# A change to a kernel

A Trainium2 kernel in Tile. Each change is traced through the code before it is run; then its result is given, and at the end why.

## The inputs

From the reference program:

~~~python
D_MODEL = 1024
BATCH = 1
SEQ = 512
DEPTH = 2
GRID_W = 64
CTX_LEN = 256
ROPE_THETA = 10000.0
NORM_EPS = 1e-6
SUBLN_EPS = 1e-5
LN_EPS = 1e-5
Q_BLOCK = 128
A_GROUPS = 8
A_WIDTH = D_MODEL // 2
A_GROUP_DIM = A_WIDTH // A_GROUPS
A_CHUNK = 128
B_HEADS = 4
B_HEAD_DIM = 64
B_V_DIM = 2 * B_HEAD_DIM
B_WIDTH = B_HEADS * B_V_DIM
B_QK = B_HEADS * 2 * B_HEAD_DIM
EVEN_IN = 3 * A_WIDTH + 2 * B_QK + 2 * B_WIDTH
EVEN_MIX = A_WIDTH + B_WIDTH
EVEN_SPLITS = (A_WIDTH, 2 * A_WIDTH, 3 * A_WIDTH, 3 * A_WIDTH + B_QK,
               3 * A_WIDTH + 2 * B_QK, 3 * A_WIDTH + 2 * B_QK + B_WIDTH)
C_HEADS = 8
C_NOPE = 128
C_ROPE = 64
C_V = 128
C_Q_RANK = 256
C_KV_RANK = 128
C_WIDTH = C_HEADS * C_V
ODD_IN = C_Q_RANK + C_KV_RANK + C_ROPE + C_WIDTH
ODD_SPLITS = (C_Q_RANK, C_Q_RANK + C_KV_RANK, C_Q_RANK + C_KV_RANK + C_ROPE)
N_EVEN = (DEPTH + 1) // 2
N_ODD = DEPTH // 2
kernel_name = 'hybrid_gmlp_diffattn_mla_prefix_dit'
F32 = jnp.float32
~~~

The reference program's inputs, by name, type and shape:

~~~text
x: float32 [1, 512, 1024]
c: float32 [1, 1024]
ctx: float32 [1, 256, 1024]
c_ctx: float32 [1024]
norm_w: float32 [2, 1024]
ada_w: float32 [2, 1024, 3072]
ada_b: float32 [2, 3072]
even_w_in: float32 [1, 1024, 3584]
a_ws: float32 [1, 8, 128, 128]
a_bs: float32 [1, 8, 128]
a_ln_w: float32 [1, 512]
a_ln_b: float32 [1, 512]
b_lq1: float32 [1, 64]
b_lk1: float32 [1, 64]
b_lq2: float32 [1, 64]
b_lk2: float32 [1, 64]
b_subln_w: float32 [1, 128]
even_w_out: float32 [1, 1024, 1024]
odd_w_in: float32 [1, 1024, 1472]
c_q_norm_w: float32 [1, 256]
c_wq_b: float32 [1, 256, 1536]
c_kv_norm_w: float32 [1, 128]
c_wkv_b: float32 [1, 128, 2048]
odd_w_out: float32 [1, 1024, 1024]
final_w: float32 [1024]
~~~

## The kernel

This version passes the check below.

~~~python
import math
from contextlib import ExitStack
import numpy as np
import concourse.bass as bass
import concourse.tile as tile
from concourse import mybir
from concourse.masks import make_identity
from concourse._compat import with_exitstack
F32 = mybir.dt.float32
F32R = mybir.dt.float32r
AF = mybir.ActivationFunctionType
ALU = mybir.AluOpType
AX = mybir.AxisListType
PSUM = bass.MemoryType.PSUM
P = 128
D = 1024
NL = 512
NC_ = 256
NT = 768
LAM_INIT = 0.8 - 0.6 * math.exp(-0.3 * 0)
ROT = [i ^ 16 for i in range(32)]
KP0, KP1 = 3, 2
C_SCALE = 192.0 ** -0.5
@with_exitstack
def tile_backbone(ctx: ExitStack, tc: tile.TileContext, a: dict, out: bass.AP):
    nc = tc.nc
    PE, ACT, DVE, POOL, SP = nc.tensor, nc.scalar, nc.vector, nc.gpsimd, nc.sync
    cst = ctx.enter_context(tc.tile_pool(name="cst", bufs=1))
    wp = ctx.enter_context(tc.tile_pool(name="wp", bufs=4))
    sp = ctx.enter_context(tc.tile_pool(name="sp", bufs=2))
    ps_mm = ctx.enter_context(tc.tile_pool(name="ps_mm", bufs=2, space=PSUM))
    ps_s = ctx.enter_context(tc.tile_pool(name="ps_s", bufs=2, space=PSUM))
    ps_t = ctx.enter_context(tc.tile_pool(name="ps_t", bufs=2, space=PSUM))
    n_ = [0]
    def nm(s):
        n_[0] += 1
        return f"{s}_{n_[0]}"
    def pool(name, side):
        return tc.alloc_tile_pool(name=name, bufs=1, side=side, reuse_waits="tile")
    def til(pl, shape, dt, tag, bufs=1):
        return pl.tile(shape, dt, tag=tag, name=nm(tag), bufs=bufs)
    def mm_ps():
        return ps_mm.tile([P, 512], F32, tag="mm", name=nm("mm"))
    def tr_ps():
        return ps_t.tile([P, 512], F32, tag="tr", name=nm("tr"))
    def small(n=8):
        return sp.tile([P, n], F32, tag=f"s{n}", name=nm("s"), bufs=12 if n == 8 else 2)
    def split(src, h, l, scale=None, eng=None):
        if scale is None:
            ACT.activation(h, src, AF.Copy)
            (eng or DVE).tensor_tensor(l, src, h.bitcast(F32), op=ALU.subtract)
        else:
            ACT.activation(h, src, AF.Copy, scale=scale)
            DVE.scalar_tensor_tensor(l, src, scale, h.bitcast(F32), op0=ALU.mult, op1=ALU.subtract)
    def silu2(dst, src):
        ACT.activation(dst, src, AF.Tanh, scale=0.5)
        DVE.scalar_tensor_tensor(dst, dst, 1.0, src, op0=ALU.add, op1=ALU.mult)
    def mm3(ps, lhs, rhs, first, last):
        (lh, ll), (rh, rl) = lhs, rhs
        PE.matmul(ps, lh, rh, start=first, stop=False)
        PE.matmul(ps, lh, rl, start=False, stop=False)
        PE.matmul(ps, ll, rh, start=False, stop=last)
    def const(name, shape):
        t = cst.tile(shape, F32, name=name + "_sb")
        SP.dma_start(t, a[name])
        return t
    cvec = const("cvec", [P, 8, 2])
    p_xt = pool("xt", "left")
    p_mix = pool("mix", "left")
    p_in = pool("in", "right")
    def load_ada(pl, ch, q, bufs):
        w = til(pl, [P, 4, 512], F32, "ada", bufs)
        SP.dma_start(w, a["ada"][ch, q].rearrange("p (k n) -> p k n", k=4))
        return w
    adaw = [[load_ada(p_in, 0, q, 5) for q in range(2)]]
    xq = []
    for j in range(4):
        t = til(p_in, [P, 6, 256], F32, "x", 4)
        SP.dma_start(t, a["x"][j])
        xq.append(t)
    adab = const("adab", [P, 2, 6, 4])
    normw = const("normw", [P, 2, 8])
    ident = cst.tile([P, P], F32, name="ident")
    make_identity(nc, ident)
    ones = cst.tile([P, 1], F32, name="ones")
    DVE.memset(ones, 1.0)
    mhalf = cst.tile([P, 32], F32, name="mhalf")
    DVE.memset(mhalf, -0.5)
    def rsqrt(dst, src, n):
        POOL.tensor_tensor(dst, src, mhalf[:, :n], op=ALU.pow)
    csil = cst.tile([P, 8, 2], F32, name="csil")
    ACT.activation(csil, cvec, AF.Silu)
    AD = cst.tile([P, 2, 6, 4, 2], F32, name="AD")
    gT = cst.tile([P, 2, 8, 2], F32, name="gT")
    def shift_of(li, kt, v):
        return AD[:, li, kt // 2, kt % 2, v:v + 1]
    def ada_acc(acc, w, kts, nv, first):
        for i, kt in enumerate(kts):
            for v in range(nv):
                if first and i == 0:
                    DVE.tensor_scalar(acc[:, v, :], w[:, i, :], csil[:, kt, v:v + 1], None, op0=ALU.mult)
                else:
                    DVE.scalar_tensor_tensor(acc[:, v, :], w[:, i, :], csil[:, kt, v:v + 1], acc[:, v, :],
                                             op0=ALU.mult, op1=ALU.add)
    pick = cst.tile([P, 2, 2], F32, name="pick")
    DVE.memset(pick, 0.0)
    for v in range(2):
        DVE.memset(pick[:, v, v:v + 1], 1.0)
    def ada_finish(pl, li, j, acc, nv, w=None, kts=()):
        ps = tr_ps()
        for i, kt in enumerate(kts):
            PE.matmul(ps[:2, :], csil[:, kt, :], w[:, i, :], start=i == 0, stop=False)
        for v in range(nv):
            PE.matmul(ps[:2, :], pick[:, v, :], acc[:, v, :], start=v == 0 and not kts, stop=v == nv - 1)
        r = til(pl, [2, 512], F32, "adar", 2)
        ACT.activation(r, ps[:2, :], AF.Copy)
        ps = tr_ps()
        for b in range(4):
            PE.transpose(ps[:, 2 * b:2 * b + 2], r[:, b * P:(b + 1) * P], ident[:2, :2])
        DVE.tensor_tensor(AD[:, li, j, :, :nv], ps[:, :8].rearrange("p (b v) -> p b v", v=2)[:, :, :nv],
                          adab[:, li, j, :].unsqueeze(2).to_broadcast([P, 4, nv]), op=ALU.add)
        if j < 4:
            DVE.scalar_tensor_tensor(gT[:, li, 2 * j:2 * j + 2, :], AD[:, li, j, 2:4, :], 1.0,
                                     normw[:, li, 2 * j:2 * j + 2].unsqueeze(2).to_broadcast([P, 2, 2]),
                                     op0=ALU.add, op1=ALU.mult)
    def ada_start(j, ws):
        kp = KP0 if j == 0 else KP1
        acc = til(p_in, [P, 2, 512], F32, "acc", 2)
        ada_acc(acc, ws[0][:, kp:, :], range(kp, 4), 2, True)
        ada_acc(acc, ws[1], range(4, 8), 2, False)
        ada_finish(p_in, 0, j, acc, 2, ws[0], range(kp))
    def ada_later(li, j, nv):
        acc = til(p_ad, [P, 2, 512], F32, "acc")
        for q in range(4):
            w = til(p_ad, [P, 2, 512], F32, "ada", 3)
            SP.dma_start(w, a["ada"][6 * li + j, q // 2].rearrange("p (k n) -> p k n", k=4)[:, 2 * (q % 2):2 * (q % 2) + 2])
            ada_acc(acc, w, (2 * q, 2 * q + 1), nv, q == 0)
        ada_finish(p_ad, li, j, acc, nv)
    def gate_rows(g, li, v):
        for j in range(2):
            ps = tr_ps()
            for b in range(4):
                PE.transpose(ps[:, b * P:(b + 1) * P], AD[:, li, 4 + j, b, v:v + 1].to_broadcast([P, P]), ident)
            DVE.tensor_scalar(g[:, j * 512:(j + 1) * 512], ps, 0.5, None, op0=ALU.mult)
    def ssq_quarter(xt, acc, j, t0, n):
        for t in range(t0, t0 + n):
            jk = sp.tile([P, 256], F32, tag="junk", name=nm("junk"))
            ACT.activation(jk, xt[:, t, :], AF.Square, accum_out=acc[:, t * 4 + j:t * 4 + j + 1])
    def rstd_of(acc, t0, n):
        s = small(8)
        DVE.tensor_reduce(s[:, :n], acc[:, t0 * 4:(t0 + n) * 4].rearrange("p (t j) -> p t j", j=4), axis=AX.X, op=ALU.add)
        r = small(8)
        DVE.tensor_scalar(s[:, :n], s[:, :n], 1.0 / D, 1e-6, op0=ALU.mult, op1=ALU.add)
        rsqrt(r[:, :n], s[:, :n], n)
        return r
    def rows_of(pl, r, n):
        rb = til(pl, [P, n * P], F32, f"rb{n}")
        ps = tr_ps()
        for t in range(n):
            PE.transpose(ps[:, t * P:(t + 1) * P], r[:, t:t + 1].to_broadcast([P, P]), ident)
        DVE.tensor_copy(rb, ps[:, :n * P])
        return rb
    def modulate(pl, li, xt, j, rb, xh, xl, v):
        t0, n = ((0, 4), (4, 2))[v]
        cols = slice(t0 * P, (t0 + n) * P)
        for i in range(2):
            kt = 2 * j + i
            ps = tr_ps()
            for t in range(n):
                PE.transpose(ps[:, t * P:(t + 1) * P], xt[:, t0 + t, i * P:(i + 1) * P], ident)
            m = til(pl, [P, NL], F32, "xm", 2)[:, :n * P]
            DVE.scalar_tensor_tensor(m, ps[:, :n * P], gT[:, li, kt, v:v + 1], rb, op0=ALU.mult, op1=ALU.mult)
            ACT.activation(xh[:, i, cols], m, AF.Identity, bias=shift_of(li, kt, v), scale=1.0)
            DVE.scalar_tensor_tensor(xl[:, i, cols], m, shift_of(li, kt, v), xh[:, i, cols].bitcast(F32),
                                     op0=ALU.add, op1=ALU.subtract)
    def load_w(src, pl=None, nb=0, eng=POOL, tags=("wo", "wo")):
        raw = wp.tile([P, 1024], F32, tag="raw", name=nm("wr"), bufs=2)
        SP.dma_start(raw, src)
        if pl is None:
            h, l = (wp.tile([P, 1024], F32R, tag="w" + s, name=nm("w" + s)) for s in "hl")
        else:
            h, l = (til(pl, [P, 1024], F32R, t, nb) for t in tags)
        split(raw, h, l, eng=eng)
        return h, l
    def load_w256(srcs, pl=None, nb=0, eng=POOL):
        return [[x.rearrange("p (k n) -> p k n", k=4) for x in load_w(s, pl, nb, eng)] for s in srcs]
    def proj_tok(XT, w, pairs, evac):
        for p in pairs:
            ps = mm_ps().rearrange("p (i n) -> p i n", i=2)
            for i in range(2):
                t = 2 * p + i
                for kt in range(8):
                    XH, XL = XT[kt // 2]
                    s = (slice(None), kt % 2, slice(t * P, (t + 1) * P))
                    wh, wl = w[kt // 4]
                    mm3(ps[:, i, :], (XH[s], XL[s]), (wh[:, kt % 4, :], wl[:, kt % 4, :]), kt == 0, kt == 7)
            evac(p, ps)
    def proj_feat(XT, w, spans):
        h, l = (x.rearrange("p (k n) -> p k n", k=8) for x in w)
        res = []
        for t0, n in spans:
            ps = mm_ps()
            for kt in range(8):
                XH, XL = XT[kt // 2]
                s = (slice(None), kt % 2, slice(t0, t0 + n))
                mm3(ps[:, :n], (h[:, kt, :], l[:, kt, :]), (XH[s], XL[s]), kt == 0, kt == 7)
            res.append(ps[:, :n])
        return res
    SPANS = ((0, NL), (NL, NC_))
    def rope(pl, raw, dst):
        sh = til(pl, [P, NL], F32, "sh")
        DVE.stream_shuffle(sh, raw, ROT)
        POOL.tensor_tensor(dst, raw, cos, op=ALU.mult)
        POOL.tensor_tensor(sh, sh, sin, op=ALU.mult)
        DVE.tensor_tensor(dst, dst, sh, op=ALU.add)
    def half(r0):
        return slice(r0, r0 + 64)
    def stack_q(pl, q, n):
        qs = til(pl, [P, 2, n], F32R, "qs", 2)
        for m in range(2):
            a_, b_ = half(64 * m), half(64 - 64 * m)
            ACT.activation(qs[a_, m, :], q[a_, :n], AF.Copy)
            DVE.tensor_tensor(qs[b_, m, :], q[a_, :n], qs[a_, m, :].bitcast(F32), op=ALU.subtract)
        return qs
    def softmax_exp(S, e, sm, col, K):
        nmx = small(8)
        v = S if K == NT else S[:, :1, :]
        w = 384 if K == NT else 256
        DVE.tensor_reduce(nmx[:, :1], v[:, :, :w], axis=AX.XY, op=ALU.max, negate=True)
        ACT.activation(e.rearrange("p (c k) -> p c k", k=w), v[:, :, :w], AF.Exp, bias=nmx[:, :1],
                       scale=1.0, accum_out=sm[:, col:col + 1])
    def s_chunks(K):
        return ((0, 0, 384), (1, 384, 384)) if K == NT else ((0, NL, 256),)
    ada_start(0, adaw[0])
    acc = small(24)
    for j in range(4):
        ssq_quarter(xq[j], acc, j, 0, 4)
        for t in (4, 5):
            jk = til(p_in, [P, 256], F32, "jk")
            DVE.scalar_tensor_tensor(jk, xq[j][:, t, :], 1.0, xq[j][:, t, :], op0=ALU.mult, op1=ALU.mult,
                                     accum_out=acc[:, t * 4 + j:t * 4 + j + 1])
    rb = [rows_of(p_in, rstd_of(acc, t0, n), n) for t0, n in ((0, 4), (4, 2))]
    wch = a["ew"]
    avb = [mm_ps() for _ in range(2)]
    for _ in range(2):
        S = ps_s.tile([P, 2, 512], F32, tag="S", name=nm("S"))
        avb += [S[:, c, :] for c in range(2)]
    XT = [tuple(til(p_xt, [P, 2, NT], F32R, f"x{s}{j}") for s in "hl") for j in range(4)]
    for j in range(4):
        xh, xl = XT[j]
        for v in range(2):
            modulate(p_in, 0, xq[j], j, rb[v], xh, xl, v)
        wh, wl = (x.rearrange("p (k n) -> p k n", k=2) for x in load_w(wch[j]))
        if j < 3:
            adaw.append([load_ada(p_in, j + 1, q, 5) for q in range(2)])
            ada_start(j + 1, adaw[j + 1])
        for t in range(6):
            for i in range(2):
                s = (slice(None), i, slice(t * P, (t + 1) * P))
                mm3(avb[t], (xh[s], xl[s]), (wh[:, i, :], wl[:, i, :]), j == 0 and i == 0, j == 3 and i == 1)
    p_in.release()
    p_a = pool("pa", "right")
    p_ad = pool("ad", "right")
    cos = const("cos", [P, NL])
    sin = const("sin", [P, NL])
    absT = const("absT", [P, 8])
    subw = const("subw", [P, 1])
    lqk = const("lqk", [P, 4, 64])
    lnwb = til(p_a, [P, 2, 512], F32, "lnwb")
    SP.dma_start(lnwb, a["lnwb"])
    DVE.tensor_scalar(subw, subw, 1.0 - LAM_INIT, None, op0=ALU.mult)
    gav = [til(p_a, [P, 512], F32, "gav", 6) for _ in range(6)]
    for t in range(6):
        ACT.activation(gav[t], avb[t], AF.Gelu)
    for j in range(2):
        ada_later(0, 4 + j, 2)
    au = [til(p_mix, [P, 6, 256], F32, "au", 2) for _ in range(2)]
    for b in range(2):
        def ev(p, ps, b=b):
            ACT.activation(au[b][:, 2 * p:2 * p + 2, :], ps, AF.Gelu)
        proj_tok(XT, load_w256(wch[4 + 2 * b:6 + 2 * b]), range(3), ev)
    vnh, vnl = (til(p_a, [P, 6, 512], F32R, "vn" + s) for s in "hl")
    mv = til(p_a, [P, 6, 2], F32, "mv")
    for t in range(6):
        st = small(8)
        DVE.bn_stats(st[:, :6], gav[t])
        DVE.bn_aggr(mv[:, t, :], st[:, :6])
    lrs = small(8)
    lva = small(8)
    DVE.tensor_scalar(lva[:, :6], mv[:, :, 1], 1e-5, None, op0=ALU.add)
    rsqrt(lrs[:, :6], lva[:, :6], 6)
    for t in range(6):
        v = gav[t]
        DVE.tensor_scalar(v, v, mv[:, t, 0:1], lrs[:, t:t + 1], op0=ALU.subtract, op1=ALU.mult)
        DVE.tensor_tensor(v, v, lnwb[:, 0, :], op=ALU.mult)
        DVE.tensor_tensor(v, v, lnwb[:, 1, :], op=ALU.add)
        split(v, vnh[:, t, :], vnl[:, t, :])
    wsh, wsl = (x.rearrange("p (g n) -> p g n", g=8) for x in load_w(a["wsT"], p_a, 2))
    for g in range(8):
        ps = mm_ps()
        o = ps[:, :384].rearrange("p (t n) -> p t n", t=6)
        s = (slice(None), slice(None), slice(g * 64, (g + 1) * 64))
        mm3(o, (wsh[:, g, :], wsl[:, g, :]), (vnh[s], vnl[s]), True, True)
        u = au[g // 4][:, :, (g % 4) * 64:(g % 4 + 1) * 64]
        DVE.scalar_tensor_tensor(u, o, absT[:, g:g + 1], u,
                                 op0=ALU.add, op1=ALU.mult)
    for j in range(4):
        ada_later(1, j, 2)
    for j in range(2):
        ada_later(1, 4 + j, 1)
    for b in range(2):
        def ev(p, ps, b=b):
            z = sp.tile([P, 2, 256], F32, tag="z", name=nm("z"))
            ACT.activation(z, ps, AF.Silu)
            POOL.tensor_tensor(au[b][:, 2 * p:2 * p + 2, :], au[b][:, 2 * p:2 * p + 2, :], z, op=ALU.mult)
        proj_tok(XT, load_w256(wch[8 + 2 * b:10 + 2 * b]), range(3), ev)
    p_ad.release()
    p_a.release()
    p_b = pool("pb", "right")
    nlam = cst.tile([P, 1], F32, name="nlam")
    lpr = sp.tile([P, 2, 64], F32, tag="junk", name="lpr")
    DVE.tensor_tensor(lpr, lqk[:, 0::2, :], lqk[:, 1::2, :], op=ALU.mult)
    lsum = small(8)
    DVE.tensor_reduce(lsum[:, :2], lpr, axis=AX.X, op=ALU.add)
    ob = []
    def diff_head(h, V):
        qr = til(p_b, [P, NT], F32, "qr", 2)
        raw = til(p_b, [P, NL], F32, "rw")
        pl, pc = proj_feat(XT, load_w(wch[16 + 2 * h]), SPANS)
        evac = ACT.activation(raw, pl, AF.Copy, scale=0.125)
        if h == 0:
            with tc.issue_after(evac.ins):
                ACT.activation(lsum[:, 2:4], lsum[:, :2], AF.Exp)
            DVE.tensor_tensor(nlam, lsum[:, 3:4], lsum[:, 2:3], op=ALU.subtract)
            DVE.tensor_scalar(nlam, nlam, -LAM_INIT, None, op0=ALU.add)
        ACT.activation(qr[:, NL:], pc, AF.Copy, scale=0.125)
        rope(p_b, raw, qr[:, :NL])
        QS = stack_q(p_b, qr, NT)
        kr = til(p_b, [P, NT], F32, "qr", 2)
        raw = til(p_b, [P, NL], F32, "rw")
        pl, pc = proj_feat(XT, load_w(wch[17 + 2 * h]), SPANS)
        ACT.activation(raw, pl, AF.Copy)
        ACT.activation(kr[:, NL:], pc, AF.Copy)
        rope(p_b, raw, kr[:, :NL])
        KS = til(p_b, [P, 2, NT], F32R, "ks", 2)
        KL = til(p_b, [P, NT], F32R, "kl", 2)
        for m in range(2):
            a_, b_ = half(64 * m), half(64 - 64 * m)
            ACT.activation(KS[a_, m, :], kr[a_, :], AF.Copy)
            ACT.activation(KS[b_, m, :], kr[a_, :], AF.Copy)
            DVE.tensor_tensor(KL[a_, :], kr[a_, :], KS[a_, m, :].bitcast(F32), op=ALU.subtract)
        rr = small(8)
        for pair in range(3):
            K = NT if pair < 2 else NC_
            kts = list(range(6)) if pair < 2 else [4, 5]
            es = []
            for i in range(2):
                qt = 2 * pair + i
                e0, e1 = (til(p_b, [P, K], F32, "e", 6) for _ in range(2))
                sm = small(8)
                for m in range(2):
                    S = ps_s.tile([P, 2, 512], F32, tag="S", name=nm("S"))
                    for c, k0, n in s_chunks(K):
                        PE.matmul(S[:, c, :n], QS[:, m, qt * P:(qt + 1) * P], KS[:, m, k0:k0 + n], start=True, stop=False)
                        PE.matmul(S[:, c, :n], QS[half(64 * m), m, qt * P:(qt + 1) * P], KL[half(64 * m), k0:k0 + n],
                                  start=False, stop=True)
                    softmax_exp(S, (e0, e1)[m], sm, m, K)
                DVE.reciprocal(rr[:, qt:qt + 1], sm[:, 0:1])
                w1 = small(8)
                DVE.reciprocal(w1[:, 0:1], sm[:, 1:2])
                DVE.scalar_tensor_tensor(w1[:, 1:2], sm[:, 0:1], nlam, w1[:, 0:1], op0=ALU.mult, op1=ALU.mult)
                DVE.scalar_tensor_tensor(e0, e1, w1[:, 1:2], e0, op0=ALU.mult, op1=ALU.add)
                es.append(e0)
            ah, al = [], []
            for j in range(len(kts) // 2):
                ps = tr_ps()
                for i in range(2):
                    for q in range(2):
                        PE.transpose(ps[:, i * 256 + q * P:i * 256 + (q + 1) * P],
                                     es[q][:, (2 * j + i) * P:(2 * j + i + 1) * P], ident)
                pv = ps.rearrange("p (i n) -> p i n", i=2)
                ah.append(til(p_b, [P, 2, 256], F32R, "ah", 4))
                al.append(til(p_b, [P, 2, 256], F32R, "al", 4))
                split(pv, ah[j], al[j])
            ps = tr_ps()
            for j, kt in enumerate(kts):
                s = (slice(None), kt, slice((h % 2) * P, (h % 2 + 1) * P))
                mm3(ps[:, :256], (V[0][s], V[1][s]), (ah[j // 2][:, j % 2, :], al[j // 2][:, j % 2, :]), j == 0, j == len(kts) - 1)
            ACT.activation(ob[h // 2][:, h % 2, pair * 256:(pair + 1) * 256], ps[:, :256], AF.Copy)
        o = ob[h // 2][:, h % 2, :]
        sq = til(p_b, [P, NT], F32, "e", 6)
        ACT.activation(sq, o, AF.Square)
        ps = tr_ps()
        for t in range(6):
            PE.matmul(ps[:, t:t + 1], sq[:, t * P:(t + 1) * P], ones, start=True, stop=True)
        r = small(8)
        rq = small(8)
        DVE.tensor_tensor(rq[:, :6], rr[:, :6], rr[:, :6], op=ALU.mult)
        DVE.scalar_tensor_tensor(r[:, :6], ps[:, :6], 1.0 / 128, rq[:, :6], op0=ALU.mult, op1=ALU.mult)
        DVE.tensor_scalar(r[:, :6], r[:, :6], 1e-5, None, op0=ALU.add)
        rsqrt(r[:, :6], r[:, :6], 6)
        DVE.tensor_tensor(r[:, :6], r[:, :6], rr[:, :6], op=ALU.mult)
        for t0, n in ((0, 4), (4, 2)):
            ps = tr_ps()
            for t in range(n):
                PE.transpose(ps[:, t * P:(t + 1) * P], r[:, t0 + t:t0 + t + 1].to_broadcast([P, P]), ident)
            s = slice(t0 * P, (t0 + n) * P)
            DVE.scalar_tensor_tensor(o[:, s], o[:, s], subw, ps[:, :n * P], op0=ALU.mult, op1=ALU.mult)
    for hp in range(2):
        V = tuple(til(p_b, [P, 6, 256], F32R, "v", 3) for _ in range(2))
        def ev(p, ps, V=V):
            split(ps, V[0][:, 2 * p:2 * p + 2, :], V[1][:, 2 * p:2 * p + 2, :])
        proj_tok(XT, load_w256(wch[12 + 2 * hp:14 + 2 * hp]), range(3), ev)
        ob.append(til(p_mix, [P, 2, NT], F32, "ob", 2))
        for h in (2 * hp, 2 * hp + 1):
            diff_head(h, V)
    p_b.release()
    p_res = pool("res", "right")
    p_mt = pool("mt", "right")
    MT = [None] * 4
    xres = []
    for hp in range(2):
        MT[2 + hp] = tuple(til(p_mt, [P, 2, NT], F32R, "mt", 8) for _ in range(2))
        for i in range(2):
            h = 2 * hp + i
            o = ob[hp][:, i, :]
            for (t0, n), ps in zip(SPANS, proj_feat(XT, load_w(wch[24 + h]), SPANS)):
                z = sp.tile([P, 512], F32, tag="z", name=nm("z"))
                silu2(z[:, :n], ps)
                POOL.tensor_tensor(o[:, t0:t0 + n], o[:, t0:t0 + n], z[:, :n], op=ALU.mult)
            split(o, MT[2 + hp][0][:, i, :], MT[2 + hp][1][:, i, :])
    for b in range(2):
        MT[b] = tuple(til(p_mt, [P, 2, NT], F32R, "mt", 8) for _ in range(2))
        for i in range(2):
            for t0, n in ((0, 4), (4, 2)):
                ps = tr_ps()
                for t in range(n):
                    PE.transpose(ps[:, t * P:(t + 1) * P], au[b][:, t0 + t, i * P:(i + 1) * P], ident)
                s = slice(t0 * P, (t0 + n) * P)
                split(ps[:, :n * P], MT[b][0][:, i, s], MT[b][1][:, i, s], scale=2.0)
    for j in range(4):
        t = til(p_res, [P, 6, 256], F32, "xr", 4)
        SP.dma_start(t, a["x"][j])
        xres.append(t)
    acc = small(24)
    p_mix.release()
    p_xt.release()
    p_wo = pool("wo", "right")
    gate0 = [til(p_wo, [P, D], F32, "gate", 2) for _ in range(2)]
    for v in range(2):
        gate_rows(gate0[v], 0, v)
    def even_out(j, w, pairs):
        def ev(p, ps):
            y = sp.tile([P, 2, 256], F32, tag="z", name=nm("y"))
            g = gate0[p // 2][:, j * 256:(j + 1) * 256].unsqueeze(1).to_broadcast([P, 2, 256])
            DVE.tensor_tensor(y, ps, g, op=ALU.mult)
            x_ = xres[j][:, 2 * p:2 * p + 2, :]
            POOL.tensor_tensor(x_, x_, y, op=ALU.add)
            ssq_quarter(xres[j], acc, j, 2 * p, 2)
        proj_tok(MT, w, pairs, ev)
    for j in range(2):
        even_out(j, load_w256(a["ewo"][2 * j:2 * j + 2], eng=DVE), range(3))
    wo = [load_w256(a["ewo"][2 * j:2 * j + 2], p_wo, 8, DVE) for j in (2, 3)]
    for j in (2, 3):
        even_out(j, wo[j - 2], range(2))
    p_xt = pool("xt1", "left")
    p_n = pool("n1", "left")
    XT = [tuple(til(p_xt, [P, 2, NT], F32R, f"x{s}{j}") for s in "hl") for j in range(4)]
    wod = []
    for c in range(4):
        raw = wp.tile([P, 2, 448], F32, tag="raw", name=nm("wr"), bufs=2)
        SP.dma_start(raw, a["owa"][c].rearrange("p (k n) -> p k n", n=448))
        h, l = (wp.tile([P, 2, 448], F32R, tag="w" + s, name=nm("w" + s)) for s in "hl")
        split(raw, h, l, eng=POOL)
        wod.append((h, l))
    for v, (t0, n) in enumerate(((0, 4), (4, 2))):
        if v == 1:
            for j in (2, 3):
                even_out(j, wo[j - 2], range(2, 3))
        rb = rows_of(p_n, rstd_of(acc, t0, n), n)
        for j in range(4):
            modulate(p_n, 1, xres[j], j, rb, *XT[j], v)
    p_n.release()
    p_wo.release()
    p_mt.release()
    p_ol = pool("ol", "right")
    p_r = pool("r1", "left")
    cqw = const("cqw", [P, 2])
    ckw = const("ckw", [P, 1])
    cr = til(p_r, [P, 6, 448], F32, "cr")
    krt = til(p_r, [P, NT], F32, "krt")
    Vp = tuple(til(p_ol, [P, 6, P], F32R, f"vp{s}") for s in "hl")
    Kp = tuple(til(p_ol, [P, NT], F32R, f"kp{s}") for s in "hl")
    KR = tuple(til(p_ol, [P, NT], F32R, f"kr{s}") for s in "hl")
    CQ = [tuple(til(p_ol, [P, NL], F32R, f"cq{s}{i}") for s in "hl") for i in range(2)]
    def low_rank(t0, n, c0, banks):
        for kt in range(8):
            XH, XL = XT[kt // 2]
            wh, wl = wod[kt // 2]
            for t in range(n):
                s = (slice(None), kt % 2, slice((t0 + t) * P, (t0 + t + 1) * P))
                mm3(banks[t][:, c0:448], (XH[s], XL[s]), (wh[:, kt % 2, c0:], wl[:, kt % 2, c0:]), kt == 0, kt == 7)
        cut = 0 if c0 == 0 else 256
        cq, ckv, kr = cr[:, :, :256], cr[:, :, 256:384], cr[:, :, 384:448]
        st = small(8)
        for t in range(n):
            DVE.tensor_copy(cr[:, t0 + t, cut:], banks[t][:, cut:448])
            jk = sp.tile([P, 256], F32, tag="junk", name=nm("junk"))
            ACT.activation(jk[:, :P], ckv[:, t0 + t, :], AF.Square, accum_out=st[:, t:t + 1])
            if c0 == 0:
                jk = sp.tile([P, 256], F32, tag="junk", name=nm("junk"))
                ACT.activation(jk, cq[:, t, :], AF.Square, accum_out=st[:, n + t:n + t + 1])
        m = 2 * n if c0 == 0 else n
        DVE.tensor_scalar(st[:, :n], st[:, :n], 1.0 / 128, 1e-6, op0=ALU.mult, op1=ALU.add)
        if c0 == 0:
            DVE.tensor_scalar(st[:, n:m], st[:, n:m], 1.0 / 256, 1e-6, op0=ALU.mult, op1=ALU.add)
        rsqrt(st[:, :m], st[:, :m], m)
        for t in range(n):
            DVE.tensor_scalar(ckv[:, t0 + t, :], ckv[:, t0 + t, :], st[:, t:t + 1], None, op0=ALU.mult)
        if c0 == 0:
            for t in range(n):
                DVE.tensor_scalar(cq[:, t, :], cq[:, t, :], st[:, n + t:n + t + 1], C_SCALE, op0=ALU.mult, op1=ALU.mult)
            for i in range(2):
                ps = tr_ps()
                for t in range(4):
                    PE.transpose(ps[:, t * P:(t + 1) * P], cq[:, t, i * P:(i + 1) * P], ident)
                split(ps, CQ[i][0], CQ[i][1], scale=cqw[:, i:i + 1])
        split(ckv[:, t0:t0 + n, :], Vp[0][:, t0:t0 + n, :], Vp[1][:, t0:t0 + n, :])
        s = slice(t0 * P, (t0 + n) * P)
        ps = tr_ps()
        for t in range(n):
            PE.transpose(ps[:, t * P:(t + 1) * P], ckv[:, t0 + t, :], ident)
        split(ps[:, :n * P], Kp[0][:, s], Kp[1][:, s], scale=ckw)
        ps = tr_ps()
        for t in range(n):
            PE.transpose(ps[:64, t * P:(t + 1) * P], kr[:, t0 + t, :], ident)
        ACT.activation(krt[:64, s], ps[:64, :n * P], AF.Copy)
        DVE.tensor_copy(krt[64:, s], ps[:64, :n * P])
        if c0 == 0:
            krr = til(p_r, [P, NL], F32, "krr")
            rope(p_r, krt[:, s], krr)
            split(krr, KR[0][:, s], KR[1][:, s])
        else:
            split(krt[:, s], KR[0][:, s], KR[1][:, s])
    S = [ps_s.tile([P, 2, 512], F32, tag="S", name=nm("S")) for _ in range(2)]
    low_rank(0, 4, 0, [s_[:, c, :] for s_ in S for c in range(2)])
    low_rank(4, 2, 192, [mm_ps(), mm_ps()])
    zT = []
    def head_gates(hs):
        for h in hs:
            if h % 2 == 0:
                zT.append(til(p_ol, [P, 2, NL], F32, "zT", 4))
            w = load_w(a["owz"][h], p_ol, 2, eng=DVE, tags=(("qs", "qs"), ("qn", "qn"))[h]) if h < 2 else load_w(a["owz"][h], eng=DVE)
            (ps,) = proj_feat(XT, w, SPANS[:1])
            silu2(zT[h // 2][:, h % 2, :], ps)
    head_gates(range(2))
    wqT = [til(p_ol, [P, 4, 256], F32, "zT", 4) for _ in range(2)]
    for i in range(2):
        SP.dma_start(wqT[i], a["wqT"][i].rearrange("p (h n) -> p h n", h=4))
    wkT = til(p_ol, [P, 8, P], F32, "zT", 4)
    SP.dma_start(wkT, a["wkT"].rearrange("p (h n) -> p h n", h=8))
    WQ = []
    for i in range(2):
        WQ.append(tuple(til(p_ol, [P, 8, P], F32R, f"wqk{s}{i}") for s in "hl"))
        for hq in range(2):
            ps = mm_ps()
            for k in range(4):
                h = 4 * hq + k
                PE.matmul(ps[:, k * P:(k + 1) * P], wqT[h // 4][:, h % 4, i * P:(i + 1) * P], wkT[:, h, :],
                          start=True, stop=True)
            pv = ps.rearrange("p (k n) -> p k n", k=4)
            split(pv, WQ[i][0][:, 4 * hq:4 * hq + 4, :], WQ[i][1][:, 4 * hq:4 * hq + 4, :])
    p_r.release()
    head_gates(range(2, 6))
    wv = tuple(x.rearrange("p (h n) -> p h n", h=8) for x in load_w(a["wv"], eng=DVE))
    wqr = tuple(x.rearrange("p (k n) -> p k n", k=2) for x in load_w(a["wqr"], eng=DVE))
    def rope_queries(hp):
        ps = mm_ps()
        for i in range(2):
            s = (slice(None), i, slice(hp * P, (hp + 1) * P))
            mm3(ps, (wqr[0][s], wqr[1][s]), CQ[i], i == 0, i == 1)
        raw = til(sp, [P, NL], F32, "z", 2)
        ACT.activation(raw, ps, AF.Copy)
        qrt = til(p_ol, [P, NL], F32, "qr")
        rope(p_ol, raw, qrt)
        return stack_q(p_ol, qrt, NL)
    def latent_queries(h):
        ps = mm_ps()
        for i in range(2):
            mm3(ps, (WQ[i][0][:, h, :], WQ[i][1][:, h, :]), CQ[i], i == 0, i == 1)
        QN = til(p_ol, [P, 2, NL], F32R, "qn", 2)
        split(ps, QN[:, 0, :], QN[:, 1, :])
        return QN
    QRs = [rope_queries(0)]
    QNs = [latent_queries(0)]
    head_gates((6, 7))
    p_xt.release()
    p_mc = pool("mc", "left")
    p_c2 = pool("pc2", "left")
    MC = [tuple(til(p_mc, [P, 2, NL], F32R, "mc", 8) for _ in range(2)) for _ in range(4)]
    for h in range(8):
        m = h % 2
        if m == 0 and h < 6:
            QRs.append(rope_queries(h // 2 + 1))
        if h < 7:
            QNs.append(latent_queries(h + 1))
        QR, QN = QRs[h // 2], QNs[h]
        osp = til(p_c2, [P, 2, NL], F32R, "op", 1)
        for pair in range(2):
            es = []
            for q in range(2):
                qs = slice((2 * pair + q) * P, (2 * pair + q + 1) * P)
                S = ps_s.tile([P, 2, 512], F32, tag="S", name=nm("S"))
                for c, k0, n in s_chunks(NT):
                    ks = slice(k0, k0 + n)
                    o = S[:, c, :n]
                    PE.matmul(o, QR[:, m, qs], KR[0][:, ks], start=True, stop=False)
                    PE.matmul(o, QR[half(64 * m), m, qs], KR[1][half(64 * m), ks], start=False, stop=False)
                    mm3(o, (QN[:, 0, qs], QN[:, 1, qs]), (Kp[0][:, ks], Kp[1][:, ks]), False, True)
                e = til(p_c2, [P, NT], F32, "e", 5)
                sm = small(8)
                softmax_exp(S, e, sm, 0, NT)
                r = small(8)
                DVE.reciprocal(r[:, :1], sm[:, :1])
                ACT.activation(e, e, AF.Copy, scale=r[:, :1])
                es.append(e)
            ah, al = [], []
            for j in range(3):
                ps = tr_ps()
                for i in range(2):
                    for q in range(2):
                        PE.transpose(ps[:, i * 256 + q * P:i * 256 + (q + 1) * P],
                                     es[q][:, (2 * j + i) * P:(2 * j + i + 1) * P], ident)
                pv = ps.rearrange("p (i n) -> p i n", i=2)
                ah.append(til(p_c2, [P, 2, 256], F32R, "ah", 4))
                al.append(til(p_c2, [P, 2, 256], F32R, "al", 4))
                split(pv, ah[j], al[j])
            ps = tr_ps()
            for kt in range(6):
                mm3(ps[:, :256], (Vp[0][:, kt, :], Vp[1][:, kt, :]), (ah[kt // 2][:, kt % 2, :], al[kt // 2][:, kt % 2, :]), kt == 0, kt == 5)
            s = slice(pair * 256, (pair + 1) * 256)
            split(ps[:, :256], osp[:, 0, s], osp[:, 1, s], scale=ckw)
        ps = tr_ps()
        mm3(ps, (wv[0][:, h, :], wv[1][:, h, :]), (osp[:, 0, :], osp[:, 1, :]), True, True)
        y = sp.tile([P, 512], F32, tag="z", name=nm("y"))
        DVE.tensor_tensor(y, ps, zT[h // 2][:, h % 2, :], op=ALU.mult)
        split(y, MC[h // 2][0][:, h % 2, :NL], MC[h // 2][1][:, h % 2, :NL])
    p_c2.release()
    p_ol.release()
    p_wo = pool("wo1", "right")
    gate1, finw = (til(p_wo, [P, D], F32, "gate", 2) for _ in range(2))
    gate_rows(gate1, 1, 0)
    SP.dma_start(finw, a["finw"])
    acc = small(24)
    yt = [til(p_wo, [P, D], F32, "yt", 4) for _ in range(4)]
    def odd_out(j, w, ts):
        c = slice(j * 256, (j + 1) * 256)
        for t in ts:
            ps = mm_ps()[:, :256]
            for h in range(8):
                MH, ML = MC[h // 2]
                s = (slice(None), h % 2, slice(t * P, (t + 1) * P))
                wh, wl = w[h // 4]
                mm3(ps, (MH[s], ML[s]), (wh[:, h % 4, :], wl[:, h % 4, :]), h == 0, h == 7)
            x_ = xres[j][:, t, :]
            y = sp.tile([P, 256], F32, tag="z", name=nm("y"))
            DVE.tensor_tensor(y, ps, gate1[:, c], op=ALU.mult)
            DVE.tensor_tensor(x_, x_, y, op=ALU.add)
            jk = sp.tile([P, 256], F32, tag="junk", name=nm("junk"))
            ACT.activation(jk, x_, AF.Square, accum_out=acc[:, t * 4 + j:t * 4 + j + 1])
            (POOL if j < 2 else DVE).tensor_tensor(yt[t][:, c], x_, finw[:, c], op=ALU.mult)
    odd_out(0, load_w256(a["owo"][0:2]), range(4))
    wo = [load_w256(a["owo"][2 * j:2 * j + 2], p_wo, 12, DVE) for j in range(1, 4)]
    odd_out(1, wo[0], range(4))
    for t in range(4):
        for j in (2, 3):
            odd_out(j, wo[j - 1], (t,))
        rs = rstd_of(acc, t, 1)
        DVE.tensor_scalar(yt[t][:, :640], yt[t][:, :640], rs[:, :1], None, op0=ALU.mult)
        ACT.activation(yt[t][:, 640:], yt[t][:, 640:], AF.Copy, scale=rs[:, :1])
        SP.dma_start(out[t * P:(t + 1) * P, :], yt[t])
    p_wo.release()
    p_mc.release()
    p_res.release()
def _rope_tables():
    inv = np.float32(10000.0) ** (-np.arange(0, 32, 2, dtype=np.float32) / np.float32(32))
    tok = np.arange(NL)
    ang_r = (tok // 64).astype(np.float32)[:, None] * inv[None, :]
    ang_c = (tok % 64).astype(np.float32)[:, None] * inv[None, :]
    ang = np.concatenate([ang_r, ang_r, ang_c, ang_c], axis=-1)
    sign = np.where((np.arange(64) % 32) < 16, -1.0, 1.0).astype(np.float32)
    cos, sin = np.cos(ang).astype(np.float32), np.sin(ang).astype(np.float32) * sign
    return np.ascontiguousarray(np.tile(cos.T, (2, 1))), np.ascontiguousarray(np.tile(sin.T, (2, 1)))
def _chunks(w, cols, nk):
    K, N = w.shape
    v = w.reshape(K // (P * nk), nk, P, N // cols, cols)
    return v.transpose(3, 0, 2, 1, 4).reshape(-1, P, nk * cols)
def _layout(i):
    A = {k: np.asarray(v) for k, v in i.items()}
    r = {}
    x = np.concatenate([A["x"][0], A["ctx"][0]], 0)
    r["x"] = x.reshape(6, P, 4, 256).transpose(2, 1, 0, 3)
    c = np.stack([A["c"][0], A["c_ctx"]], 0)
    r["cvec"] = c.reshape(2, 8, P).transpose(2, 1, 0)
    r["normw"] = A["norm_w"].reshape(2, 8, P).transpose(2, 0, 1)
    ada, adab = [], []
    for li in range(2):
        for j in range(4):
            cols = np.r_[j * 256:(j + 1) * 256, D + j * 256:D + (j + 1) * 256]
            ada.append(_chunks(A["ada_w"][li][:, cols], 512, 4))
            adab.append(A["ada_b"][li][cols])
        for j in range(2):
            cols = slice(2 * D + j * 512, 2 * D + (j + 1) * 512)
            ada.append(_chunks(A["ada_w"][li][:, cols], 512, 4))
            adab.append(A["ada_b"][li][cols])
    r["ada"] = np.stack(ada)
    r["adab"] = np.stack(adab).reshape(2, 6, 4, P).transpose(3, 0, 1, 2)
    r["cos"], r["sin"] = _rope_tables()
    r["absT"] = A["a_bs"][0].T
    r["subw"] = A["b_subln_w"][0][:, None]
    lqk = np.stack([A["b_lq1"][0], A["b_lk1"][0], A["b_lq2"][0], A["b_lk2"][0]])
    r["lqk"] = np.broadcast_to(lqk, (P, 4, 64))
    r["lnwb"] = np.broadcast_to(np.stack([A["a_ln_w"][0], A["a_ln_b"][0]]), (P, 2, 512))
    w = A["even_w_in"][0]
    au, av, az = w[:, :512], w[:, 512:1024], w[:, 1024:1536]
    bq, bk, bv, bz = w[:, 1536:2048], w[:, 2048:2560], w[:, 2560:3072], w[:, 3072:]
    qk = np.stack([_chunks(bq, 128, 8), _chunks(bk, 128, 8)], 1).reshape(8, P, 1024)
    r["ew"] = np.concatenate([_chunks(av, 512, 2), _chunks(au, 256, 4), _chunks(az, 256, 4), _chunks(bv, 256, 4),
                              qk, _chunks(bz, 128, 8)])
    r["wsT"] = A["a_ws"][0].transpose(2, 0, 1).reshape(P, 1024)
    r["ewo"] = _chunks(A["even_w_out"][0], 256, 4)
    o = A["odd_w_in"][0]
    owa = o[:, :448].reshape(8, P, 448).transpose(1, 0, 2)
    r["owa"] = owa.reshape(P, 4, 896).transpose(1, 0, 2)
    r["owz"] = _chunks(o[:, 448:], 128, 8)
    wq = A["c_wq_b"][0].reshape(256, 8, 192)
    r["wqT"] = wq[:, :, :128].transpose(2, 1, 0).reshape(P, 2, 1024).transpose(1, 0, 2)
    r["wqr"] = wq[:, :, 128:].reshape(2, P, 512).transpose(1, 0, 2).reshape(P, 1024)
    wkv = A["c_wkv_b"][0].reshape(128, 8, 256)
    r["wkT"] = wkv[:, :, :128].transpose(2, 1, 0).reshape(P, 1024)
    r["wv"] = wkv[:, :, 128:].reshape(P, 1024)
    r["cqw"] = A["c_q_norm_w"][0].reshape(2, P).T
    r["ckw"] = A["c_kv_norm_w"][0][:, None]
    r["owo"] = _chunks(A["odd_w_out"][0], 256, 4)
    r["finw"] = np.broadcast_to(A["final_w"], (P, D))
    return {k: np.ascontiguousarray(v, dtype=np.float32) for k, v in r.items()}
def kernel(**inputs):
    import concourse.bacc as bacc
    from concourse.bass_utils import run_bass_kernel_spmd
    arrays = _layout(inputs)
    nc = bacc.Bacc("TRN2", target_bir_lowering=False, num_devices=1, dynamic_dma_scratch_size=1024)
    aps = {k: nc.dram_tensor("in_" + k, v.shape, F32, kind="ExternalInput").ap() for k, v in arrays.items()}
    out = nc.dram_tensor("out_dram", (NL, D), F32, kind="ExternalOutput").ap()
    with tile.TileContext(nc) as tc:
        tile_backbone(tc, aps, out)
    r = run_bass_kernel_spmd(nc, [{"in_" + k: v for k, v in arrays.items()}], core_ids=[0])
    return np.asarray(r.results[0]["out_dram"]).reshape(1, NL, D)
~~~

## The check

Each version is built for the chip and then run in the instruction-level simulator with its race detector on. The run must end, and the outputs must be finite and agree with the reference within bounds. A version can fail by a data race, a semaphore race, a deadlock, NaN or inf, wrong values, a read of memory that it has not written, or a refusal by the build. The simulator fills memory that was never written with NaN and refuses most reads of bytes that still belong to an earlier tile. Tile gives a tile its slot at its first write; tiles of one tag take their slots in the order in which the code first writes them, while other ready work may be reordered; a deadlock over slots is found when the kernel is built.

## Change 1, to the kernel above

~~~diff
--- before.py
+++ after.py
@@ -19,14 +19,14 @@
 NT = 768
 LAM_INIT = 0.8 - 0.6 * math.exp(-0.3 * 0)
 ROT = [i ^ 16 for i in range(32)]
-KP0, KP1 = 3, 2
+KP0, KP1 = 4,2
 C_SCALE = 192.0 ** -0.5
 @with_exitstack
 def tile_backbone(ctx: ExitStack, tc: tile.TileContext, a: dict, out: bass.AP):
     nc = tc.nc
     PE, ACT, DVE, POOL, SP = nc.tensor, nc.scalar, nc.vector, nc.gpsimd, nc.sync
     cst = ctx.enter_context(tc.tile_pool(name="cst", bufs=1))
-    wp = ctx.enter_context(tc.tile_pool(name="wp", bufs=4))
+    wp = ctx.enter_context(tc.tile_pool(name="wp", bufs=3))
     sp = ctx.enter_context(tc.tile_pool(name="sp", bufs=2))
     ps_mm = ctx.enter_context(tc.tile_pool(name="ps_mm", bufs=2, space=PSUM))
     ps_s = ctx.enter_context(tc.tile_pool(name="ps_s", bufs=2, space=PSUM))
@@ -65,6 +65,7 @@
         SP.dma_start(t, a[name])
         return t
     cvec = const("cvec", [P, 8, 2])
+    p_bg = pool("bg", "left")
     p_xt = pool("xt", "left")
     p_mix = pool("mix", "left")
     p_in = pool("in", "right")
@@ -73,13 +74,21 @@
         SP.dma_start(w, a["ada"][ch, q].rearrange("p (k n) -> p k n", k=4))
         return w
     adaw = [[load_ada(p_in, 0, q, 5) for q in range(2)]]
-    xq = []
-    for j in range(4):
-        t = til(p_in, [P, 6, 256], F32, "x", 4)
-        SP.dma_start(t, a["x"][j])
-        xq.append(t)
     adab = const("adab", [P, 2, 6, 4])
     normw = const("normw", [P, 2, 8])
+    xq = [til(p_in, [P, 6, 256], F32, "x", 4) for _ in range(4)]
+    def load_x(t0, n):
+        for j in range(4):
+            SP.dma_start(xq[j][:, t0:t0 + n, :], a["x"][j][:, t0:t0 + n, :])
+    def load_raw(src):
+        raw = wp.tile([P, 1024], F32, tag="raw", name=nm("wr"), bufs=2)
+        SP.dma_start(raw, src)
+        return raw
+    load_x(0, 4)
+    wch = a["ew"]
+    w0 = load_raw(wch[0])
+    adaw.append([load_ada(p_in, 1, q, 5) for q in range(2)])
+    load_x(4, 2)
     ident = cst.tile([P, P], F32, name="ident")
     make_identity(nc, ident)
     ones = cst.tile([P, 1], F32, name="ones")
@@ -112,8 +121,11 @@
             PE.matmul(ps[:2, :], csil[:, kt, :], w[:, i, :], start=i == 0, stop=False)
         for v in range(nv):
             PE.matmul(ps[:2, :], pick[:, v, :], acc[:, v, :], start=v == 0 and not kts, stop=v == nv - 1)
-        r = til(pl, [2, 512], F32, "adar", 2)
-        ACT.activation(r, ps[:2, :], AF.Copy)
+        r = sp.tile([P, 512], F32, tag="z", name=nm("adar"))[:2, :]
+        if kts and j == 0:
+            DVE.tensor_copy(r, ps[:2, :])
+        else:
+            ACT.activation(r, ps[:2, :], AF.Copy)
         ps = tr_ps()
         for b in range(4):
             PE.transpose(ps[:, 2 * b:2 * b + 2], r[:, b * P:(b + 1) * P], ident[:2, :2])
@@ -129,13 +141,21 @@
         ada_acc(acc, ws[0][:, kp:, :], range(kp, 4), 2, True)
         ada_acc(acc, ws[1], range(4, 8), 2, False)
         ada_finish(p_in, 0, j, acc, 2, ws[0], range(kp))
-    def ada_later(li, j, nv):
-        acc = til(p_ad, [P, 2, 512], F32, "acc")
-        for q in range(4):
-            w = til(p_ad, [P, 2, 512], F32, "ada", 3)
-            SP.dma_start(w, a["ada"][6 * li + j, q // 2].rearrange("p (k n) -> p k n", k=4)[:, 2 * (q % 2):2 * (q % 2) + 2])
-            ada_acc(acc, w, (2 * q, 2 * q + 1), nv, q == 0)
-        ada_finish(p_ad, li, j, acc, nv)
+    def ada_chunks():
+        for li, j, nv in [(0, 4, 2), (0, 5, 2)] + [(1, j, 2) for j in range(4)] + [(1, 4, 1), (1, 5, 1)]:
+            acc = til(p_bg, [P, 2, 512], F32, "acc")
+            for kt in range(8):
+                w = til(p_bg, [P, 1, 512], F32, "ada", 3)
+                SP.dma_start(w, a["ada"][6 * li + j, kt // 4].rearrange("p (k n) -> p k n", k=4)[:, kt % 4:kt % 4 + 1])
+                ada_acc(acc, w, (kt,), nv, kt == 0)
+                yield
+            ada_finish(p_bg, li, j, acc, nv)
+            yield
+    ada_rest = ada_chunks()
+    rate = [0]
+    def behind(n):
+        for _ in range(n):
+            next(ada_rest, None)
     def gate_rows(g, li, v):
         for j in range(2):
             ps = tr_ps()
@@ -174,8 +194,10 @@
             DVE.scalar_tensor_tensor(xl[:, i, cols], m, shift_of(li, kt, v), xh[:, i, cols].bitcast(F32),
                                      op0=ALU.add, op1=ALU.subtract)
     def load_w(src, pl=None, nb=0, eng=POOL, tags=("wo", "wo")):
-        raw = wp.tile([P, 1024], F32, tag="raw", name=nm("wr"), bufs=2)
-        SP.dma_start(raw, src)
+        raw = load_raw(src)
+        behind(rate[0])
+        return split_w(raw, pl, nb, eng, tags)
+    def split_w(raw, pl=None, nb=0, eng=POOL, tags=("wo", "wo")):
         if pl is None:
             h, l = (wp.tile([P, 1024], F32R, tag="w" + s, name=nm("w" + s)) for s in "hl")
         else:
@@ -233,14 +255,41 @@
         return ((0, 0, 384), (1, 384, 384)) if K == NT else ((0, NL, 256),)
     ada_start(0, adaw[0])
     acc = small(24)
+    def ssq_vector(j, t):
+        jk = til(p_in, [P, 256], F32, "jk", 2)
+        DVE.scalar_tensor_tensor(jk, xq[j][:, t, :], 1.0, xq[j][:, t, :], op0=ALU.mult, op1=ALU.mult,
+                                 accum_out=acc[:, t * 4 + j:t * 4 + j + 1])
     for j in range(4):
-        ssq_quarter(xq[j], acc, j, 0, 4)
-        for t in (4, 5):
-            jk = til(p_in, [P, 256], F32, "jk")
-            DVE.scalar_tensor_tensor(jk, xq[j][:, t, :], 1.0, xq[j][:, t, :], op0=ALU.mult, op1=ALU.mult,
-                                     accum_out=acc[:, t * 4 + j:t * 4 + j + 1])
-    rb = [rows_of(p_in, rstd_of(acc, t0, n), n) for t0, n in ((0, 4), (4, 2))]
-    wch = a["ew"]
+        ssq_quarter(xq[j], acc, j, 0, 3)
+        ssq_vector(j, 3)
+    rs = [rstd_of(acc, 0, 4)]
+    w0 = split_w(w0)
+    for j in range(4):
+        ssq_quarter(xq[j], acc, j, 4, 1)
+        ssq_vector(j, 5)
+    rs.append(rstd_of(acc, 4, 2))
+    def modulate_in(j, v, xh, xl):
+        t0, n = ((0, 4), (4, 2))[v]
+        cols = slice(t0 * P, (t0 + n) * P)
+        for t in range(n):
+            x_ = xq[j][:, t0 + t, :]
+            if t % 2 and j == 0:
+                DVE.tensor_scalar(x_, x_, rs[v][:, t:t + 1], None, op0=ALU.mult)
+            else:
+                ACT.activation(x_, x_, AF.Copy, scale=rs[v][:, t:t + 1])
+        for i in range(2):
+            kt = 2 * j + i
+            ps = tr_ps()[:, :n * P]
+            for t in range(n):
+                PE.transpose(ps[:, t * P:(t + 1) * P], xq[j][:, t0 + t, i * P:(i + 1) * P], ident)
+            m = til(p_in, [P, NL], F32, "xm", 2)[:, :n * P]
+            g = gT[:, 0, kt, v:v + 1]
+            ACT.activation(xh[:, i, cols], ps, AF.Identity, bias=shift_of(0, kt, v), scale=g)
+            if j == 0 and v == 0:
+                DVE.tensor_scalar(m, ps, g, shift_of(0, kt, v), op0=ALU.mult, op1=ALU.add)
+            else:
+                ACT.activation(m, ps, AF.Identity, bias=shift_of(0, kt, v), scale=g)
+            DVE.tensor_tensor(xl[:, i, cols], m, xh[:, i, cols].bitcast(F32), op=ALU.subtract)
     avb = [mm_ps() for _ in range(2)]
     for _ in range(2):
         S = ps_s.tile([P, 2, 512], F32, tag="S", name=nm("S"))
@@ -249,10 +298,11 @@
     for j in range(4):
         xh, xl = XT[j]
         for v in range(2):
-            modulate(p_in, 0, xq[j], j, rb[v], xh, xl, v)
-        wh, wl = (x.rearrange("p (k n) -> p k n", k=2) for x in load_w(wch[j]))
+            modulate_in(j, v, xh, xl)
+        wh, wl = (x.rearrange("p (k n) -> p k n", k=2) for x in (load_w(wch[j]) if j else w0))
         if j < 3:
-            adaw.append([load_ada(p_in, j + 1, q, 5) for q in range(2)])
+            if j:
+                adaw.append([load_ada(p_in, j + 1, q, 5) for q in range(2)])
             ada_start(j + 1, adaw[j + 1])
         for t in range(6):
             for i in range(2):
@@ -260,7 +310,6 @@
                 mm3(avb[t], (xh[s], xl[s]), (wh[:, i, :], wl[:, i, :]), j == 0 and i == 0, j == 3 and i == 1)
     p_in.release()
     p_a = pool("pa", "right")
-    p_ad = pool("ad", "right")
     cos = const("cos", [P, NL])
     sin = const("sin", [P, NL])
     absT = const("absT", [P, 8])
@@ -272,13 +321,6 @@
     gav = [til(p_a, [P, 512], F32, "gav", 6) for _ in range(6)]
     for t in range(6):
         ACT.activation(gav[t], avb[t], AF.Gelu)
-    for j in range(2):
-        ada_later(0, 4 + j, 2)
-    au = [til(p_mix, [P, 6, 256], F32, "au", 2) for _ in range(2)]
-    for b in range(2):
-        def ev(p, ps, b=b):
-            ACT.activation(au[b][:, 2 * p:2 * p + 2, :], ps, AF.Gelu)
-        proj_tok(XT, load_w256(wch[4 + 2 * b:6 + 2 * b]), range(3), ev)
     vnh, vnl = (til(p_a, [P, 6, 512], F32R, "vn" + s) for s in "hl")
     mv = til(p_a, [P, 6, 2], F32, "mv")
     for t in range(6):
@@ -295,6 +337,12 @@
         DVE.tensor_tensor(v, v, lnwb[:, 0, :], op=ALU.mult)
         DVE.tensor_tensor(v, v, lnwb[:, 1, :], op=ALU.add)
         split(v, vnh[:, t, :], vnl[:, t, :])
+    rate[0] = 3
+    au = [til(p_mix, [P, 6, 256], F32, "au", 2) for _ in range(2)]
+    for b in range(2):
+        def ev(p, ps, b=b):
+            ACT.activation(au[b][:, 2 * p:2 * p + 2, :], ps, AF.Gelu)
+        proj_tok(XT, load_w256(wch[4 + 2 * b:6 + 2 * b]), range(3), ev)
     wsh, wsl = (x.rearrange("p (g n) -> p g n", g=8) for x in load_w(a["wsT"], p_a, 2))
     for g in range(8):
         ps = mm_ps()
@@ -304,17 +352,13 @@
         u = au[g // 4][:, :, (g % 4) * 64:(g % 4 + 1) * 64]
         DVE.scalar_tensor_tensor(u, o, absT[:, g:g + 1], u,
                                  op0=ALU.add, op1=ALU.mult)
-    for j in range(4):
-        ada_later(1, j, 2)
-    for j in range(2):
-        ada_later(1, 4 + j, 1)
     for b in range(2):
         def ev(p, ps, b=b):
             z = sp.tile([P, 2, 256], F32, tag="z", name=nm("z"))
             ACT.activation(z, ps, AF.Silu)
             POOL.tensor_tensor(au[b][:, 2 * p:2 * p + 2, :], au[b][:, 2 * p:2 * p + 2, :], z, op=ALU.mult)
         proj_tok(XT, load_w256(wch[8 + 2 * b:10 + 2 * b]), range(3), ev)
-    p_ad.release()
+    rate[0] = 3
     p_a.release()
     p_b = pool("pb", "right")
     nlam = cst.tile([P, 1], F32, name="nlam")
@@ -414,6 +458,7 @@
         ob.append(til(p_mix, [P, 2, NT], F32, "ob", 2))
         for h in (2 * hp, 2 * hp + 1):
             diff_head(h, V)
+    rate[0] = 3
     p_b.release()
     p_res = pool("res", "right")
     p_mt = pool("mt", "right")
@@ -487,6 +532,7 @@
     p_r = pool("r1", "left")
     cqw = const("cqw", [P, 2])
     ckw = const("ckw", [P, 1])
+    rate[0] = 2
     cr = til(p_r, [P, 6, 448], F32, "cr")
     krt = til(p_r, [P, NT], F32, "krt")
     Vp = tuple(til(p_ol, [P, 6, P], F32R, f"vp{s}") for s in "hl")
@@ -617,7 +663,7 @@
                     PE.matmul(o, QR[:, m, qs], KR[0][:, ks], start=True, stop=False)
                     PE.matmul(o, QR[half(64 * m), m, qs], KR[1][half(64 * m), ks], start=False, stop=False)
                     mm3(o, (QN[:, 0, qs], QN[:, 1, qs]), (Kp[0][:, ks], Kp[1][:, ks]), False, True)
-                e = til(p_c2, [P, NT], F32, "e", 5)
+                e = til(p_c2, [P, NT], F32, "e", 4)
                 sm = small(8)
                 softmax_exp(S, e, sm, 0, NT)
                 r = small(8)
@@ -682,6 +728,7 @@
     p_wo.release()
     p_mc.release()
     p_res.release()
+    p_bg.release()
 def _rope_tables():
     inv = np.float32(10000.0) ** (-np.arange(0, 32, 2, dtype=np.float32) / np.float32(32))
     tok = np.arange(NL)
~~~

### Trace

1. The hunks, in order.
- `KP0, KP1 = 4,2`: the split of the j=0 ada product between PE and DVE.
- `wp` goes from 4 to 3 buffers per tag (tags `wh`, `wl`; `raw` keeps 2).
- New pool `p_bg` on the left side, opened before `p_xt` and `p_mix`, and the last one that a `release()` call closes.
- x is loaded in two row parts; `w0` and the j=1 ada weights load earlier.
- `ada_finish`: `r` moves to `sp` tag `z`, with a DVE copy when j is 0.
- `ada_later` becomes the generator `ada_chunks`, stepped by `behind(rate[0])` inside `load_w`.
- `load_w` is split into `load_raw` and `split_w`.
- `modulate_in` scales x in place; `rb` leaves the first layer.
- `p_ad` goes; the au projection moves below the layer norm; `rate` is set in several places; `e` in `p_c2` drops from 5 to 4.

2. Generator count. Each of 8 chunks yields 8 times for kt and once after `ada_finish`, so 72 steps finish all. Rate 0 covers the `load_w(wch[j])` calls for j=1..3. At rate 3: au has 4 loads (12), `wsT` 1 (15), az 4 (27), V 4 in all and q/k 8 (63), then bz 4 (75). The first reader after that is `gate_rows(gate0[v], 0, v)`, which follows the bz loop. Every AD and gT column of the later chunks is therefore written before its reader. Extra steps meet `next(ada_rest, None)`.

3. Is a generator step able to hold a PSUM bank across a caller? `ada_finish` takes two `tr` tiles and reads both before it returns, and `load_w` runs before the caller's `mm_ps()`. No bank is held. Tag `acc` in `p_bg` has one slot, and its last reader is in the finish before the next chunk's first write.

4. `wp` at 3 buffers. `wod` keeps four `wh` and four `wl` alive. The fourth split waits for `wod[0]`, whose last readers are the kt=0,1 matmuls of `low_rank(4, 2, 192, ...)`. Those write `mm` banks and need only `XT` and `wod[0]`, not `wod[3]`. Ready work may be reordered, so they can go ahead of the blocked kt=6,7 matmuls of the first `low_rank`. No cycle appears in the data. Later `wv` and `wqr` hold two slots, and `head_gates((6, 7))` passes through the third from the free pool. This is tight, but it closes on the free-pool rule.

5. Space, in bytes per partition, at the phase with `p_ol` and `p_r` open:
- cst about 6880, wp 8192 + 24576 = 32768, sp 6720: 46368.
- bg 4096 + 3 × 2048 = 10240.
- res 24576, ol 79872, xt1 49152, r1 17920.
- Total 228128.

With the 1024-byte scratch the kernel asks for, 229376 − 1024 = 228352, so 224 bytes remain. The `p_n`/`p_wo` phase sums to 227616. The attention phase with `e` at 4 sums to 226592. The SBUF page of the Trainium skill gives 224 KiB active per partition; the exact builder reserve beyond the scratch is not printed. The sum fits on what is printed.

6. The early loads. `adaw` holds indices 0 and 1 before the loop; j=1 appends 2 and j=2 appends 3, and `ada_start(j + 1, adaw[j + 1])` reads indices 1, 2, 3. Tag `ada` has 5 slots; the sixth tile waits until one of the earlier five is released, such as `adaw[0][0]` or `adaw[0][1]`, both read by the earlier `ada_start(0, ...)`. `w0` is rebound by `split_w(w0)` to the pair before `j == 0` uses it. Order closes.

7. `modulate_in`. The in-place scale of `x_` follows the square sums, which Tile orders as WAR. `rs[v][:, t:t + 1]` has columns 0..3 or 0..1, which `rstd_of` writes. Each `acc` column is also written: t 0–2 by ACT and 3 by DVE, then 4 by ACT and 5 by DVE. `xl = m − xh` uses the same affine as `xh`. PSUM is read by ACT and DVE only, with one PSUM tensor input. `gT[:, 0, kt, v]` comes from `ada_finish` of the same j, emitted before. Nothing is found here.

8. `KP0 = 4`, traced through `ada_start(0, adaw[0])`. `kp = KP0 if j == 0 else KP1` gives 4. The first accumulate is `ada_acc(acc, ws[0][:, kp:, :], range(kp, 4), 2, True)`. `ws[0]` is `[P, 4, 512]`, so the slice `4:` has zero rows and `range(4, 4)` is empty. With `kts` empty the loop body runs no trip, and no instruction is emitted.

9. Is `acc` written by anything else before the second call? `acc = til(p_in, [P, 2, 512], F32, "acc", 2)` is a fresh tile with no memset. The only initialising write is `DVE.tensor_scalar(acc[:, v, :], ...)`, guarded by `if first and i == 0`. The second call passes `False`: `ada_acc(acc, ws[1], range(4, 8), 2, False)`.

First trip: i=0, kt=4, v=0. The guard is false, so the `scalar_tensor_tensor` branch runs with `acc[:, v, :]` as its second tensor input. That is 512 floats per partition that no instruction has written. The same holds for v=1. Trips kt=5..7 add to the result.

In the earlier code `KP0` was 3, so `range(3, 4)` had one trip, kt=3, and it initialised `acc`. For j=1..3 `KP1` is 2 and `range(2, 4)` still initialises. The fault is confined to j=0.

10. Does `ada_finish` avoid `acc` when PE takes kt 0..3? No. It runs `PE.matmul(ps[:2, :], pick[:, v, :], acc[:, v, :], start=v == 0 and not kts, ...)` for both v, so the unwritten content is added into PSUM. From there it goes to `AD[:, 0, 0]`, `gT[:, 0, 0:2]` and then `XT[0]`, which every projection uses. `acc` is the first tile of its tag and the region has had no earlier owner, so the content is the NaN fill.

11. Weighing. Steps 2, 3, 6 and 7 close; steps 4 and 5 are tight but close on the printed lines. Step 9 is certain on every schedule and is met among the first DVE instructions: an accumulate that reads a tile with no writer. If the simulator did not stop at the read, NaN would spread to the output; a refusal of the empty slice at build is a lesser possibility. The forecast is a failure by a read of never-written memory.

Verdict before the run: it reads memory that it has not written, or goes out of bounds (chance of passing: 3 in 100).

### Result

The version read memory that it had not written, or went out of bounds.

~~~text
RuntimeError: Attempt to read data for sbuf tensor acc_10_130 (id: 25) accessed memory that's uninitialized
~~~

## Trying a fix

Step 9 found this fault: `acc_10_130` is the tag `acc` tile of `ada_start(0, adaw[0])`, the tenth name that `nm` hands out. `KP0` at 4 leaves only the second `ada_acc` call, whose False skips the initialising write. That call must initialise `acc` when `kp` is 4.

~~~diff
--- before.py
+++ after.py
@@ -140,5 +140,5 @@
         acc = til(p_in, [P, 2, 512], F32, "acc", 2)
         ada_acc(acc, ws[0][:, kp:, :], range(kp, 4), 2, True)
-        ada_acc(acc, ws[1], range(4, 8), 2, False)
+        ada_acc(acc, ws[1], range(4, 8), 2, kp == 4)
         ada_finish(p_in, 0, j, acc, 2, ws[0], range(kp))
     def ada_chunks():
~~~

For j=0 the kt=4 trip now writes `acc[:, v, :]` with `tensor_scalar` for both v, and kt=5 to 7 add to it; PE adds kt 0 to 3, so all eight terms count once. For j=1 to 3 `kp` is 2 and the flag stays False. No tile or space total changes. The failed run already got past the build, so slots and the empty slice were accepted. What remains is a later race or value fault that the early stop hid, which the trace makes unlikely. Chance of passing: 90 in 100.

The patched version passed the check.

The run confirms that the build and the numbers stand once kt=4 initialises `acc` for j=0; the patched version was not run on a chip. The patch cures the fault: it adds a writer before the first read. It gives up no line of the change, since kt 0 to 3 stay on PE. No other place needs mending, as `ada_chunks` initialises at `kt == 0`. The other hunks passed only together, so none is proven alone.

## Why change 1 failed

The deciding rule, that a version may not read memory it has not written, comes from the check as stated. Before the change `KP0` of 3 protected these lines: `range(3, 4)` made one trip, and kt=3 wrote `acc` with the plain multiply. On a chip the code would add whatever SBUF held into the `pick` matmuls, so the first layer's shift and scale for j=0 would depend on that content (not run).

The trace in hindsight. Steps 8 and 9 decided it: the empty `range(4, 4)`, then the second call with `False`. Step 10 is false in "which every projection uses": `even_out` projects `MT`, and the odd layer builds a new `XT`, so those meet the bad values only indirectly. Step 1 is inexact in "with a DVE copy when j is 0": the condition is `kts and j == 0`, so the chunk (1, 0, 2), whose `kts` is empty, still copies on ACT. Step 4 leaned on scheduling freedom and step 5 on an unprinted reserve. The failing version was built and reached the simulator, so neither a slot deadlock nor a refusal for space occurred, and the empty slice was accepted. The pass of the patched version bears out the value arguments of steps 2 and 7 on this check.

To carry over. When a constant that splits an accumulation between two engines moves to the end of its range, run the shortened loop by hand and check that a write of the accumulator still comes before the first instruction that reads it.
